# A change to a kernel

A Trainium2 kernel in raw Bass. Each change is traced through the code before it is run; then its result is given, and at the end why.

## The inputs

From the reference program:

~~~python
D_MODEL = 1024
BATCH = 1
SEQ = 256
DEPTH = 2
CHUNK = 64
EPS = 1e-6
CONV_CH = D_MODEL // 2
CONV_WIDTH = 31
GLA_HEADS = 4
GLA_DK = D_MODEL // 16
GLA_DV = D_MODEL // 8
GLA_GATE_RANK = 16
GLA_GATE_TAU = 16.0
FOX_HEADS = 16
FOX_HD = D_MODEL // FOX_HEADS
Q_BLOCK = 128
PEER_HEADS = 8
PEER_NKEYS = 128
PEER_N = PEER_NKEYS * PEER_NKEYS
PEER_QDIM = 256
PEER_TOPK = 16
PEER_TOKEN_BLOCK = 128
EVEN_IN = 2 * CONV_CH + 2 * GLA_HEADS * GLA_DK + 2 * GLA_HEADS * GLA_DV + GLA_GATE_RANK
ODD_IN = 3 * FOX_HEADS * FOX_HD + FOX_HEADS
DEPTH_2 = 1
HEAD_DIM = 64
NSA_HEADS = 8
NSA_KV_HEADS = 2
NSA_GROUP = NSA_HEADS // NSA_KV_HEADS
SB_HEADS = 8
CMP_BLOCK = 32
CMP_STRIDE = 16
CMP_HIDDEN = HEAD_DIM
SEL_BLOCK = 64
SEL_TOPK = 16
WINDOW = 512
NSA_QBLOCK = 64
SB_QBLOCK = 128
N_BUCKETS = 32
MAX_DISTANCE = 128
D_FF = 4 * D_MODEL
FORCED_BONUS = 1e4
NEG_BLOCK = -1e9
NEG_LOGIT = -1e30
Q_A_W = NSA_HEADS * HEAD_DIM
KV_A_W = NSA_KV_HEADS * HEAD_DIM
GATE_A_W = NSA_HEADS * 3
def setup_inputs(seed=0):
    out = dict(first_inputs(seed))
    for name, value in second_inputs(seed + 1).items():
        if name != "x":
            out[name + "_2"] = value
    return out
def setup_inputs(seed=0):
    import zlib
    import numpy as np
    out = dict(_drawn_inputs(seed))
    spreads = {}
    factors = {'ev_conv_ln_b': 5.232,
     'ev_gate_b': 3.277,
     'od_q_norm_g': 4.989,
     'od_k_norm_g': 5.228,
     'ffn_norm': 4.26,
     'rel_bias_2': 4.926,
     'norm1_g_2': 8.0,
     'norm2_g_2': 7.97,
     'cmp_pos_2': 3.343,
     'cmp_k_w1_2': 5.302,
     'cmp_k_w2_2': 5.366,
     'q_norm_g_2': 8.0,
     'k_norm_g_2': 8.0}
    for name, (base, spread) in spreads.items():
        noise = np.random.default_rng([zlib.crc32(name.encode()), seed]).standard_normal(out[name].shape)
        drawn = base * np.exp(spread * noise) if base else spread * noise
        out[name] = jnp.asarray(drawn.astype(out[name].dtype))
    for name, factor in factors.items():
        out[name] = (out[name] * factor).astype(out[name].dtype)
    return out
~~~

## The kernel

This version passes the check below. Parts that the changes do not touch are left out, as marked.

~~~python
from contextlib import ExitStack
import numpy as np
import concourse.bass as bass
import concourse.mybir as mybir
F32 = mybir.dt.float32
F32R = mybir.dt.float32r
F16 = mybir.dt.float16
U32 = mybir.dt.uint32
ALU = mybir.AluOpType
ACT = mybir.ActivationFunctionType
AX = mybir.AxisListType.X
T = 256
# ... lines 13 to 16 left out
NP = len(PAIRS)
# ... lines 18 to 34 left out
for _name, _w in [("ident", 128), ("ones", 128), ("bd64", 128), ("ntri", 128), ("nones", 128), ("sbm", 128), ("flip", 128),
                  ("fmask", 384), ("gm", 7 * 64), ("reset", 256), ("hot", 384), ("iota", 128), ("negrow", 8),
# ... lines 37 to 48 left out
def constants():
# ... lines 50 to 66 left out
    for lv in range(1, 7):
        g = 1 << lv
        gm[:, lv] = (s[:, None] // g == t[None, :] // g) & (s[:, None] % g < g // 2) & (t[None, :] % g >= g // 2)
    put("gm", gm)
    put("reset", np.tile((np.arange(256) % 64 != 0) * 1.0, (128, 1)))
    dist = 255 - np.arange(384)
    n = np.maximum(dist, 0)
    nf = np.maximum(n, 1).astype(np.float32)
    large = 16 + (np.log(nf / np.float32(16)) / np.float32(np.log(8.0)) * np.float32(16)).astype(np.int32)
    bucket = np.where(n < 16, n, np.minimum(large, 31))
    hot = np.zeros((33, 384))
    hot[bucket, np.arange(384)] = 1.0
    hot[:, dist < 0] = 0.0
    hot[32, dist < 0] = 1.0
    put("hot", hot)
    put("iota", np.tile(np.arange(128), (128, 1)))
    put("negrow", np.full((33, 8), NEG))
    ok = np.zeros((128, 2, 16))
    for tile in range(2):
        ok[:, tile, :15] = (tile * 128 + p)[:, None] >= (np.arange(15) * 16 + 31)[None, :]
    put("cok", ok)
    put("cneg", np.where(ok > 0, 0.0, NEG))
    put("tok", p)
    return c
TOLD_ON = {}
for _sem, _events in (
        ("gla_ac", "uhalf bf softplus lexp decay kdrow meanS ysq varL rstd o osq oln orr silu_r"),
        ("gla_ve", "usum cumsum ldiff dd level qd kd centred normed yb"),
        ("gla_pe", "gate lmm kdT kv mean var gla oss"),
        ("cmp_ac", "cmpS kc_sq kc_ln kc_r Lexp PcT"),
# ... lines 97 to 102 stand in the diff
class Marks:
    def __init__(self, nc, ctx):
        self.nc, self.ctx = nc, ctx
        self.sem, self.value, self.now, self.giver = {}, {}, {}, {}
    def count(self, giver, name, key, step):
        on = TOLD_ON.get(name, name)
        assert self.giver.setdefault(on, giver) == giver, (name, giver)
        if on not in self.sem:
            self.sem[on] = self.ctx.enter_context(self.nc.semaphore(f"s_{on}"))
        self.now[on] = self.now.get(on, 0) + step
        key = key or (self.now[on],)
        assert self.value.setdefault((name, *key), self.now[on]) == self.now[on], (name, key)
        return (name, *key)
    def of(self, name):
        return self.sem[TOLD_ON.get(name, name)]
class Done:
    def __init__(self, eng, ins, step):
        self.eng, self.ins, self.step = eng, ins, step
    def then_inc(self, name, *key):
        said = self.eng.marks.count(self.eng.name, name, key, self.step)
        if self.ins is not None:
            self.ins.then_inc(self.eng.marks.of(name), self.step)
        return said
class Engine:
    def __init__(self, name, marks, e):
        self.name, self.marks, self.e, self.seen, self.table = name, marks, e, {}, None
    def wait_ge(self, name, *key):
        if self.e is None:
            return
        sem, v = self.marks.of(name), self.marks.value[(name, *key)]
        if self.seen.get(sem.name, 0) < v:
            self.seen[sem.name] = v
            self.e.wait_ge(sem, v)
    def did(self, ins):
        return Done(self, ins, 1)
    def matmul(self, out, lhsT, rhs, start, stop, skip=False):
        return self.did(self.e and self.e.matmul(out, lhsT, rhs, start=start, stop=stop, skip_group_check=skip))
    def transpose(self, out, in_, identity):
        return self.did(self.e and self.e.transpose(out, in_, identity))
    def activation(self, out, in_, func, **kw):
        need = TABLE.get(func)
        if need and need != self.table:
            self.table = need
            if need == LNEXP and self.e:
                self.e.preload_act_table_set(need)
        return self.did(self.e and self.e.activation(out, in_, func, **kw))
# ... lines 149 to 153 left out
    def tensor_tensor(self, out, a, b, op):
        return self.did(self.e and self.e.tensor_tensor(out, a, b, op))
# ... lines 156 to 188 left out
MUL, ADD, SUB, MAX, MIN, EQ = ALU.mult, ALU.add, ALU.subtract, ALU.max, ALU.min, ALU.is_equal
COPY = ACT.Copy
class Piece:
    def __init__(self, g, name, at, width, slot, before):
        self.g, self.name, self.at, self.width, self.slot, self.before = g, name, at, width, slot, before
# ... lines 194 to 224 left out
    for layer in range(2):
# ... lines 226 to 230 left out
def build(nc, io, ctx):
# ... lines 232 to 234 left out
    AR, XR, A = 22016, 4096, 3 * WSLOT
# ... lines 236 to 238 left out
    mem = sb("mem", NW * WSLOT + AR + XR)
# ... lines 240 to 242 left out
    xT_at = (nc.sbuf_base + 31) // 32 * 32
    xTf, cst, col, small = sb("xT", 2048), sb("cst", NCST), sb("col", NCOL), sb("small", 1024)
    gtmp = sb("gtmp", 512).rearrange("p (n t) -> p n t", n=2)
    PS = ctx.enter_context(nc.psum_tensor("PS", [128, 8, 512], F32))
    def in_f32r(name, lo, n):
        return nc.alloc_sbuf_tensor_at(f"r_{name}", [128, n], F32R, offset=mem_at + 4 * (A + lo))
    def in_f16(name, at, n):
        return nc.alloc_sbuf_tensor_at(f"h_{name}", [128, n], F16, offset=at)[:, :]
# ... lines 251 to 311 left out
    def hi(ac, n):
# ... lines 313 to 315 left out
        ac.activation(sh(n), parts[n].raw, COPY).then_inc("hi", n)
# ... lines 317 to 341 left out
    def mm_pairs(pe, n, b, pair, first, start=True, stop=True, between=None):
# ... lines 343 to 350 left out
        for k in range(8):
            last = pe.matmul(PS[:, b, 0:256], l[:, k, :], first[:, k, :], False, stop and k == 7)
# ... lines 353 to 382 left out
    def square(ac, k, c, into=None):
        ac.wait_ge(*x_ready(k, c))
        ac.activation((hT if into is None else into)[:, c, :], xT[:, c, :], ACT.Square).then_inc("sq", k, c)
    def square_sum(pe, k, c, of=None):
# ... lines 387 to 389 left out
        last = pe.matmul(PS[:, 0, 0:256], ones, (hT if of is None else of)[:, c, :], c == 0, c == 7)
# ... lines 391 to 393 left out
    def squares_added(po, k, of):
        for c in range(1, 8):
# ... lines 396 to 398 left out
            po.tensor_tensor(of[:, 0, :], of[:, 0, :], of[:, c, :], ADD).then_inc("sq_add", k, c)
    def square_total(pe, k, of):
        bank_wait(pe, 0)
        pe.wait_ge("sq_add", k, 7)
        pe.matmul(PS[:, 0, 0:256], ones, of[:, 0, :], True, True).then_inc("ss", k)
        emptied[0] = ("ln", k)
    def norm_ac(ac, k, shift=None):
        ac.wait_ge("ss", k)
        ac.activation(rr_, PS[:, 0, 0:256], ACT.Ln, scale=1.0 / D, bias=epst).then_inc("ln", k)
        ac.wait_ge("ln", k)
        ac.activation(rr_, rr_, ACT.Exp, scale=-0.5).then_inc("rr", k)
        for c in range(8):
            ac.wait_ge("hP" if c % 4 == 3 else "h", k, c)
            if shift is None or c % 4 == 3:
                ac.activation(hhiv[:, c, :], hT[:, c, :], COPY).then_inc("hhi", k, c)
            else:
                ac.activation(hhiv[:, c, :], hT[:, c, :], ACT.Identity, bias=shift(c)).then_inc("hhi", k, c)
    def norm_ve(ve, k, n, gain, shift=None):
# ... lines 417 to 443 left out
    def gained_hi(ac, k, c, dst, gain):
        ac.wait_ge(*x_ready(k, c))
        ac.activation(dst[:, c, :], xT[:, c, :], ACT.Identity, scale=gain(c)).then_inc("ghi", k, c)
# ... lines 447 to 475 left out
    def scale_ac(ac, k):
        ac.wait_ge("ss", k)
        ac.wait_ge(*ac.activation(rr_, PS[:, 0, 0:256], ACT.Ln, scale=1.0 / D, bias=epst).then_inc("ln", k))
        ac.activation(rr_, rr_, ACT.Exp, scale=-0.5).then_inc("rr", k)
# ... lines 480 to 486 left out
    def turned_scale(ac, k, b):
        ac.wait_ge("rrTp", k)
        ac.activation(rrT, PS[:, b, 0:2], COPY).then_inc("rrT", k)
    def head_norm_ac(ac, src, w, sq, r, banks, key, after):
# ... lines 491 to 493 left out
        for i in range(0, w, 512):
            m = min(512, w - i)
            ac.wait_ge("hn_ss", key, i)
            ac.activation(r[:, i:i + m], PS[:, banks[i // 512], 0:m], ACT.Ln, scale=1.0 / 64, bias=epst).then_inc("hn_ln", key, i)
        ac.wait_ge("hn_ln", key, i)
        ac.activation(r[:, 0:w], r[:, 0:w], ACT.Exp, scale=-0.5).then_inc("hn_r", key)
# ... lines 500 to 532 left out
    gatef, rTf, yf, qkf, of, o2 = (take(1024) for _ in range(6))
# ... lines 534 to 558 left out
    mean4 = mean.rearrange("p (o t) -> p o t", o=1).broadcast_to([128, 4, 256])
# ... lines 560 to 600 left out
    def even_ac(ac):
# ... lines 602 to 614 left out
        def evict(n):
            ac.wait_ge("wdone", n)
            for t in range(2):
                ac.activation(vrow[:, t, :], PS[:, 6 + t, :], ACT.Identity, scale=rrT[:, t:t + 1]).then_inc("out", n, t)
# ... lines 619 to 626 left out
        for c in range(2):
            ac.wait_ge("gate", c)
            ac.activation(bf[:, 256 * c:256 * c + 256], PS[:, 6 + c, 0:256], ACT.Identity, bias=P("gb", c)).then_inc("bf", c)
        ac.wait_ge("bf", 1)
        ac.wait_ge(*ac.activation(w0, bf, ACT.Abs).then_inc("actC"))
        ac.wait_ge(*ac.activation(w1, w0, ACT.Exp, scale=-1.0).then_inc("actC"))
        ac.activation(w1, w1, ACT.Ln, bias=onet).then_inc("softplus", 0)
# ... lines 634 to 652 left out
        def products():
            for i, (c, w) in enumerate(TAPPED):
# ... lines 655 to 660 left out
                ac.activation(tapped[i % 8], up[:, c, w:w + 256], ACT.Identity, scale=P("cw", 4 * w + c), **kw).then_inc("tap", c, w)
# ... lines 662 to 670 left out
        for c in range(2):
            for t in range(2):
                ac.wait_ge("kdT", c, t)
                ac.activation(kdrow[:, t, 128 * c:128 * c + 128], PS[:, 2 + 2 * c + t, 0:128], COPY).then_inc("kdrow", c, t)
# ... lines 675 to 681 left out
        def attended(par):
            ac.wait_ge("gla", par)
            i = ac.activation(of.rearrange("p (hh par t) -> p par hh t", hh=2, par=2)[:, par, :, :],
                              PS[:, 4 + par, :].rearrange("p (hh t) -> p hh t", hh=2), COPY)
# ... lines 686 to 697 left out
        ac.activation(o2, of, ACT.Square).then_inc("osq", 0)
# ... lines 699 to 701 left out
        for i in range(2):
            ac.activation(o2[:, 512 * i:512 * i + 512], PS[:, 4 + i, :], ACT.Ln, scale=1.0 / 128, bias=epst).then_inc("oln", i)
        ac.wait_ge("oln", 1)
        ac.activation(o2, o2, ACT.Exp, scale=-0.5).then_inc("orr", 0)
# ... lines 706 to 708 left out
        ac.activation(hhi[:, 1024:2048], yTf[:, 1024:2048], COPY).then_inc("yhi", 1)
        ac.wait_ge("tapped", 3, 28)
        ac.activation(y[:, 3, :], PS[:, 7, 0:256], ACT.Identity, bias=P("cb", 3)).then_inc("convA", 3)
# ... lines 712 to 714 left out
        ac.activation(mean, PS[:, 7, 0:256], COPY, scale=1.0 / 512).then_inc("meanS", 0)
# ... lines 716 to 720 left out
        ac.wait_ge(*ac.activation(mean, PS[:, 6, 0:256], ACT.Ln, scale=1.0 / 512, bias=epst).then_inc("varL", 0))
        ac.activation(mean, mean, ACT.Exp, scale=-0.5).then_inc("rstd", 0)
        ac.ready("silu_and_others")
        ac.wait_ge("normed", 0)
        def silu(c):
            return ac.activation(yT[:, c, :], y[:, c, :], ACT.Silu, scale=P("lng", c), bias=P("lnb", c)).then_inc("actC")
        def convolved_high(c, of_silu):
            ac.wait_ge(*of_silu)
            ac.activation(hhiv[:, c, :], yT[:, c, :], COPY).then_inc("ya_hi", c)
# ... lines 730 to 747 left out
    def even_ve(ve):
# ... lines 749 to 770 left out
        def diagonals(*which):
            for i in which:
                c, w = DIAG[i]
                n = min(4, 31 - w)
                taps_c = P("cw").rearrange("p (w c) -> p w c", c=4)[:, w:w + n, c:c + 1].broadcast_to([128, n, 128])
                ve.tensor_tensor(diag[i][:, 0:n, :], ident.rearrange("p (o e) -> p o e", o=1).broadcast_to([128, n, 128]),
                                 taps_c, MUL).then_inc("diag", i)
        def level_differences(*lvs):
            for lv in lvs:
                qs, ks, by, g, h = spans(lv)
                ref = by(bf)[:, :, h - 1:h].broadcast_to([128, 512 // g, h])
# ... lines 782 to 789 left out
        def merge(i):
# ... lines 791 to 793 left out
            for half in range(2):
                rows = slice(64 * half, 64 * half + 64)
                mask = C("gm")[rows, 64 * lv:64 * lv + 64].rearrange("p (o t) -> p o t", o=1)
                for par in range(2):
# ... lines 798 to 801 left out
                    ve.copy_predicated(dst, mask.bitcast(U32).broadcast_to([64, 4, 64]), src).then_inc("merged", lv, half, par)
# ... lines 803 to 808 left out
        ve.wait_ge(*ve.scalar_tensor_tensor(bf, bf, 0.0, w1, MIN, SUB).then_inc("dveC"))
# ... lines 810 to 826 left out
        ve.tensor_tensor(w2.rearrange("p (n t) -> p n t", t=64), b4[:, :, 63:64].broadcast_to([128, 8, 64]), b4, SUB).then_inc("dd", 0)
# ... lines 828 to 894 left out
        ve.wait_ge(*ve.scalar_tensor_tensor(of, of, P("glag", 0), o2, MUL, MUL).then_inc("dveC"))
        ve.wait_ge("silu_r", 0)
        ve.tensor_tensor(yTf[:, 1024:2048], of, rTf, MUL).then_inc("yb", 0)
# ... lines 898 to 1062 left out
            out(n)
    av = mem[:, 0:32768].rearrange("p (j t) -> p j t", j=128)
    A0 = 32768 - A
    o = A0 - (4096 + 6 * 256 + 8 * (3 * 32 + 2 * (NP + 2)) + 700 + 16 * NP) - 4096
    keysb = take(2048)
    keys = keysb.rearrange("p (h n) -> p h n", h=16)
    qTb = [chunks(take(1024), 4) for _ in range(2)]
    J_EARLY, J_LATE = (A + o - 4096) // 256, (A + o) // 256
    scores = take(4096).rearrange("p (t h n) -> p t h n", t=2, h=16)
    SC, EF, GT, E1, E2 = (take(256) for _ in range(5))
    EI = take(256).bitcast(U32)
    s2 = [take(128) for _ in range(2)]
    cand, ecand = (take(8 * (NP + 2)).rearrange("p (h c) -> p h c", h=8) for _ in range(2))
    ecode = ecand.bitcast(U32)
    cand2 = [take(NP + 2)[:, 0:NP] for _ in range(2)]
    hot = take(16 * NP)
    v16 = take(256).rearrange("p (h k) -> p h k", h=8)
    i16 = take(256).bitcast(U32).rearrange("p (h k) -> p h k", h=8)
    f16 = take(256).rearrange("p (h k) -> p h k", h=8)
    p16 = take(128).bitcast(U32)
    st = take(32)
    assert o <= A0, o
    o = A0
    cbuf_at = o
    cbuf = take(1536)
    assert o <= AR, o
    cbuf_bytes = mem_at + 4 * (A + cbuf_at)
    e1T, e2T = (in_f16(f"e{i + 1}T", cbuf_bytes + 256 * i, 128) for i in range(2))
    gT = in_f16("gT", cbuf_bytes + 512, 256).rearrange("p (w t) -> p w t", w=2)
    GX, IX = cbuf[:, 640:768], cbuf[:, 768:896].bitcast(U32)
    gtile = [cbuf[:, 1024:1536]] + [hhi_raw_r[:, 512 * i:512 * i + 512] for i in range(3)]
# ... lines 1094 to 1103 stand in the diff
    NG = 32
    AFTER = [C_FROM + g * (C_TO - C_FROM) // NG for g in range(NG)]
    GROUPS = [[g for g in range(NG) if AFTER[g] == j] for j in range(128)]
    AHEAD = [4 * sum(AFTER[g] < j for g in range(NG)) for j in range(128)]
    BATCHES = ((0, 0, 4), (0, 4, 8), (1, 0, 8))
    EXP_AT = (17, 36, C_FROM - 8)
    FIRST_TOKEN = [124 - 4 * g for g in range(NG)]
    ZEROED = 8
    PAIRED = list(range(1, 126))
    u_half = [small[:, 0:256], small[:, 256:512]]
    u_half_of = lambda j: u_half[PAIRED.index(j) % 2]
    mixed = arena[:, 8192:10240].rearrange("p (n d) -> p n d", n=4)
    x_squares = chunks(arena[:, 10240:12288], 8)
    def zero_gates(sp, layer):
        if layer == 0:
            sp.wait_ge("cst", 0)
        nothing = C("fmask")[:, 0:128].rearrange("p (r t) -> p r t", r=1).broadcast_to([128, 16, 128])
        pieces_of_gd = io[f"gd{layer}"].rearrange("(m p r t) o -> m p r (t o)", m=ZEROED, p=128, r=16)
        for m in range(ZEROED):
            sp.dma_start(pieces_of_gd[m], nothing).then_inc("gz", layer, m)
    def peer(layer):
        k = 1 + 2 * layer
        WQ = []
        for p in range(4):
            piece(f"wq{layer}", p)
        for p in range(4):
            WQ.append(cut_T(f"wq{layer}", p))
        was = [done(x) for x in ring["holds"]]
        tiles, ada = [], {}
        def raw_tile(src):
            tiles.append([src, ("raw_free", layer, len(tiles) - 4) if len(tiles) >= 4 else was[0]])
# ... lines 1135 to 1158 left out
        def peer_sp(sp):
# ... lines 1160 to 1173 left out
            for i, (src, freed, _) in enumerate(tiles):
                if i == 140:
                    sp.wait_ge("prod", layer, NG - 1)
# ... lines 1177 to 1187 left out
                elif i in v_at and i >= v_at[7] and (v_at.index(i) + 9) % 4 == 0 and (v_at.index(i) + 9) // 4 < 32:
                    n = (v_at.index(i) + 9) // 4
                    sp.wait_ge("gated", layer, "first", n - 3)
# ... lines 1191 to 1202 left out
                    po.wait_ge("gates", layer, n // 64)
                if n and n % 16 == 0:
                    po.wait_ge("scat", layer, n - 1)
                po.scatter(io[f"gd{layer}"], IX[:, n:n + 1], GX[:, n:n + 1], add=n >= 16).then_inc("scat", layer, n)
        def peer_ac(ac):
            qs = [n for p in WQ for n in p]
            for i, n in enumerate(qs):
                p, j = i // 4, i % 4
                if i + 1 < len(qs) and i > 1:
                    hi(ac, n + 1)
                ac.wait_ge("wdone", n)
                if p >= 2:
                    ac.wait_ge("scored", layer, p - 2, 1)
                ac.activation(qTb[p % 2][:, j, :], PS[:, (i + 1) % 4, 0:256], COPY).then_inc("q", layer, p, j)
                if i == 0:
                    hi(ac, n + 2)
                    ac.ready(LNEXP)
                    scale_ac(ac, k)
                elif i == 2:
                    turned_scale(ac, k, 7)
                if 2 <= i < 10:
                    c = (*OWN, 3, 7)[i - 2]
                    ac.wait_ge("hP" if c % 4 == 3 else "h", k, c)
                    ac.activation(hhiv[:, c, :], hT[:, c, :], COPY).then_inc("hhi", k, c)
                if j == 3 and p >= 1:
                    score_copies(ac, p - 1)
            hi(ac, U[0])
            score_copies(ac, 3)
            for j in range(128):
                hi(ac, (U + V)[j + 1])
# ... lines 1233 to 1240 stand in the diff
                    ac.wait_ge("gmax", layer, b)
                    w = GT[:, 64 * b:64 * b + 64 * (1 + b // 2)]
# ... lines 1243 to 1248 stand in the diff
                for g in GROUPS[j - 1] if j else []:
                    ac.wait_ge("prod", layer, g)
# ... lines 1251 to 1256 stand in the diff
                if j < 48:
                    ac.wait_ge(*was[1 + j // 16])
                elif J_EARLY <= j < J_LATE:
                    ac.wait_ge("scored", layer, 3, 1)
                elif j >= J_LATE:
                    ac.wait_ge("eT", layer)
                if j in PAIRED:
                    ac.activation(u_half_of(j), PS[:, j % 4, 256:512], COPY).then_inc("uhalf", layer, j)
                else:
                    gelu(ac, j, PS[:, j % 4, :])
            ac.ready(LNEXP)
            for j in range(128):
                if j < 127:
                    coef_high(ac, j + 1)
                    hi(ac, V[j + 1])
                if j:
                    modulation_ac(ac, j - 1)
            hi(ac, V[127] + 1)
            for i in (0, 2):
                ac.wait_ge("mixed", layer, i)
                ac.activation(mixed[:, i, :], PS[:, 4 + i, :], COPY).then_inc("rows_a", layer, i)
            for c in range(8):
                if layer == 0:
                    gained_hi(ac, 2, c, hhiv, lambda c: P("od_g", c))
                    square(ac, 2, c, x_squares)
                else:
                    square(ac, 4, c)
        def gelu(ac, j, src):
            n = AHEAD[j]
            if n:
                if j >= C_FROM + 3:
# ... lines 1288 to 1293 stand in the diff
                ac.activation(scores[:, t, 4 * p:4 * p + 4, :].rearrange("p h n -> p (h n)"), PS[:, 4 + 2 * (p % 2) + t, :],
                              ACT.Identity, scale=rrT[:, t:t + 1]).then_inc("scores", layer, p, t)
        def coef_high(ac, j):
            if j >= 3:
                ac.wait_ge("wdone", V[j - 3])
            if j == 0:
                ac.wait_ge("hot", layer, NG - 1)
                ac.wait_ge("gated", layer, NG - 1)
            if j % 4 == 0:
                ac.wait_ge("gated", layer, "first", j // 4)
            if AHEAD[j]:
                ac.wait_ge("gated", layer, "tile", j)
            ac.activation(CH[j % 3][:, :], av[:, j, :], COPY).then_inc("c_hi", layer, j)
        def coef_low(ve, j):
            ve.wait_ge("c_hi", layer, j)
            ve.tensor_tensor(CL[j % 3][:, :], av[:, j, :], CH[j % 3][:, :].bitcast(F32), SUB).then_inc("c_lo", layer, j)
        def sides(ve, t, h):
            def of(i):
                k0 = 16 * i
                return (scores[:, t, 2 * h + i, :], v16[:, h, k0:k0 + 8], v16[:, h, k0 + 8:k0 + 16],
                        i16[:, h, k0:k0 + 8], i16[:, h, k0 + 8:k0 + 16])
            ve.wait_ge("scores", layer, h // 2, t)
            first, second = [], []
            for i in range(2):
                s, va = of(i)[0:2]
                first.append(ve.max(va, s).then_inc("dveC"))
            yield 9
            for i in range(2):
                s, va, _, ia, _ = of(i)
                ve.wait_ge(*first[i])
                second.append(ve.match_replace(s2[i], va, s, -3e38).then_inc("dveC"))
                ve.max_index(ia, va, s)
            yield 11
            for i in range(2):
                vb = of(i)[2]
                ve.wait_ge(*second[i])
                first[i] = ve.max(vb, s2[i]).then_inc("dveC")
            for i in range(2):
                _, _, vb, _, ib = of(i)
                ve.wait_ge(*first[i])
# ... lines 1334 to 1336 left out
        def best(ve, t, h):
            def of(i):
                at = 128 * t + 16 * (h + i)
                return cand[:, h + i, 0:NP], SC[:, at:at + 8], SC[:, at + 8:at + 16], p16[:, 16 * (h + i):16 * (h + i) + 16]
            first, second = [], []
            for i in range(2):
                c, sa = of(i)[0:2]
                first.append(ve.max(sa, c).then_inc("dveC"))
            for i in range(2):
                c, sa, _, p = of(i)
                ve.wait_ge(*first[i])
# ... lines 1348 to 1350 left out
            for i in range(2):
                ve.wait_ge(*second[i])
                first[i] = ve.max(of(i)[2], cand2[i]).then_inc("dveC")
            for i in range(2):
                _, _, sb_, p = of(i)
                ve.wait_ge(*first[i])
# ... lines 1357 to 1359 left out
        def choices(ve):
            half = lambda a, t: a[:, 128 * t:128 * t + 128]
            hv = hot.bitcast(U32).rearrange("p (k c) -> p k c", k=16)
            for b, (t, h0, h1) in enumerate(BATCHES):
# ... lines 1364 to 1369 left out
                ve.wait_ge(*ve.tensor_copy(f16[:, h0:h1], i16[:, h0:h1]).then_inc("dveC"))
                ve.wait_ge(*ve.tensor_scalar(f16[:, h0:h1, 0:16], f16[:, h0:h1, 0:16], 128.0, MUL).then_inc("dveC"))
                yield 6
                for dst, src in ((cand, v16), (ecand, f16)):
                    off = 0
                    for i0, i1, n in ((0, 1, 16), (1, 2, 8), (2, 3, 5), (3, 4, 4), (4, 5, 3), (5, 8, 2), (8, 16, 1)):
                        m = i1 - i0
                        dv = dst[:, h0:h1, off:off + m * n].rearrange("p h (i j) -> p h i j", i=m)
                        x = src[:, h0:h1, i0:i1].rearrange("p h (i o) -> p h i o", o=1).broadcast_to([128, nh, m, n])
                        z = src[:, h0:h1, 16:16 + n].rearrange("p h (o j) -> p h o j", o=1).broadcast_to([128, nh, m, n])
# ... lines 1380 to 1384 left out
                ve.scalar_tensor_tensor(ecode[:, h0:h1, 0:NP], iota[:, 0:NP].rearrange("p (o c) -> p o c", o=1).broadcast_to([128, nh, NP]),
# ... lines 1386 to 1389 left out
                places = p16[:, 16 * h0:16 * h1]
                d = ve.tensor_scalar(places, places, 14, ALU.logical_shift_left).then_inc("dveC")
                g, s = by_head(own(GT)), by_head(own(SC))
                ve.tensor_tensor(g, s, s[:, :, 0:1].broadcast_to([128, nh, 16]), SUB).then_inc("gmax", layer, b)
                for h in range(h0, h1):
                    ve.wait_ge(*d)
                    i = ve.tensor_tensor(hv, p16[:, 16 * h:16 * h + 16].rearrange("p (k o) -> p k o", o=1).broadcast_to([128, 16, NP]),
                                         ecode[:, h, 0:NP].rearrange("p (o c) -> p o c", o=1).broadcast_to([128, 16, NP]),
# ... lines 1398 to 1400 left out
                    d = ve.tensor_reduce(EF[:, 128 * t + 16 * h:128 * t + 16 * h + 16], hv, MIN).then_inc("dveC")
# ... lines 1402 to 1408 left out
                    e1, e2, ei = half(E1, 1), half(E2, 1), half(EI, 1)
                    ve.wait_ge(*ve.tensor_copy(ei, half(EF, 1)).then_inc("dveC"))
                    ve.tensor_scalar(e2.bitcast(U32), ei, 127, ALU.bitwise_and)
                    ve.wait_ge(*ve.tensor_scalar(e1.bitcast(U32), ei, 7, ALU.logical_shift_right).then_inc("dveC"))
                    ve.tensor_copy(e2, e2.bitcast(U32))
                    ve.tensor_copy(e1, e1.bitcast(U32)).then_inc("e12", layer)
                yield 10
                ve.wait_ge("gexp", layer, b)
                ve.wait_ge(*ve.tensor_reduce(st[:, 0:nh], g, ADD).then_inc("dveC"))
                ve.wait_ge(*ve.reciprocal(st[:, 8:8 + nh], st[:, 0:nh]).then_inc("dveC"))
                ve.tensor_tensor(by_head(own(GX if t == 0 else GT)), g,
                                 st[:, 8:8 + nh].rearrange("p (h o) -> p h o", o=1).broadcast_to([128, nh, 16]), MUL).then_inc("gates", layer, b)
                yield 10
        COST = 2 * (16 * 15 + 8 * 13 + 8 * 20) + 3 * (6 + 28 + 20)
        def peer_ve(ve):
            for i, n in enumerate(n for p in WQ for n in p):
                lo(ve, n + 1)
                if 2 <= i < 8:
                    c = OWN[i - 2]
                    ve.wait_ge("rr", k)
                    ve.scalar_tensor_tensor(hT[:, c, :], xT[:, c, :], gain(c), rr_, MUL, MUL).then_inc("h", k, c)
                if 3 <= i < 9:
                    c = OWN[i - 3]
                    ve.wait_ge("hhi", k, c)
                    ve.tensor_tensor(hlov[:, c, :], hT[:, c, :], hhiv[:, c, :].bitcast(F32), SUB).then_inc("hlo", k, c)
            pick, spent = choices(ve), 0
            def gate_low():
                ve.wait_ge("eT", layer)
                ve.wait_ge(*ve.scalar_tensor_tensor(gT[:, 1, :], PS[:, 4, 256:384], G_UP, gT[:, 0, :], MUL, SUB).then_inc("g_low", layer))
            def hots(g):
# ... lines 1439 to 1454 stand in the diff
                    ve.wait_ge("gelu", layer, j)
                    ahead = av[:, j, 256 - n:256]
                    ve.tensor_tensor(ahead, ahead, gtmp[:, j % 2, 0:n], MUL).then_inc("gated", layer, "tile", j)
            def gated_first(i):
                ve.wait_ge("gelu", layer, 4 * i + 3)
                ve.wait_ge(*gate_block_in(i))
                w = av[:, 4 * i:4 * i + 4, 0:128]
                ve.tensor_tensor(w, w, gtile[gslot(i)].rearrange("p (j t) -> p j t", j=4), MUL).then_inc("gated", layer, "first", i)
            for j in range(128):
                if j == C_FROM:
                    gate_low()
                    ve.wait_ge("iota2", layer)
                    hots(0)
                    hots(1)
                lo(ve, (U + V)[j + 1])
                if j == 127:
                    gated_first(0)
                while spent * (C_FROM - 3) < COST * (j + 1):
                    did = next(pick, None)
                    if did is None:
                        break
                    spent += did
                for g in GROUPS[j - 1] if j else []:
                    ve.wait_ge("placed", layer, g)
                    ve.wait_ge("gelu", layer, j - 1)
                    m = av[:, 0:j, 128 + FIRST_TOKEN[g]:132 + FIRST_TOKEN[g]]
                    ve.scalar_tensor_tensor(m, PS[:, 4 + g % 4, :].rearrange("p (t j) -> p j t", t=4)[:, 0:j, :], 1.0 / G_UP, m,
                                            MUL, MUL).then_inc("gated", layer, g)
                    if g < NG - 2:
                        hots(g + 2)
# ... lines 1485 to 1547 left out
        def modulation_ac(ac, j):
# ... lines 1549 to 1554 left out
            for m in range(4):
                d = ac.activation(ada_row[32 * m:32 * m + 1, :], PS[32 * m:32 * m + 1, g, :], COPY).then_inc("ada_row", g, m)
# ... lines 1557 to 1560 left out
        def peer_pe(pe):
# ... lines 1562 to 1571 left out
                        if j == 3:
                            m.then_inc("scored", layer, p, t)
                            emptied[b] = ("scores", layer, p, t)
            for i, n in enumerate(n for p in WQ for n in p):
                if i == 0:
                    gained_block(pe, n, 1, (ghiv, glov), k, ("q", layer, 0, 0), ())
                else:
                    bank_wait(pe, (i + 1) % 4)
                    mm_T(pe, n, PS[:, (i + 1) % 4, 0:256], (ghiv, glov), between=(lambda: square_total(pe, k, hT)) if i == 1 else None)
                    emptied[(i + 1) % 4] = ("q", layer, i // 4, i % 4)
                if i == 2:
                    turn_scale(pe, k, 7)
                if i % 4 == 3 and i >= 7:
                    score(i // 4 - 1)
            score(3)
            for j in range(128):
                if j == C_FROM - 2:
                    bank_wait(pe, 4)
                    pe.wait_ge("e12", layer)
                    pe.wait_ge("gates", layer, 2)
                    for i, m in enumerate((E1, E2, GT)):
                        last = pe.transpose(PS[:, 4, 128 * i:128 * i + 128], m[:, 128:256], ident)
                    last.then_inc("eTp", layer)
                    emptied[4] = ("g_low", layer)
                if j in PAIRED:
                    bank_wait(pe, j % 4)
                    mm_pairs(pe, U[j], j % 4, h_pairs, hhiv)
                    emptied[j % 4] = ("usum", layer, j)
                else:
                    block_T(pe, U[j], j % 4, ("gelu", layer, j), after_norm=None if j else k)
                for g in GROUPS[j]:
# ... lines 1603 to 1611 stand in the diff
                bank_wait(pe, b)
            for j in range(128):
                h, l = (a(V[j]).rearrange("p c e -> p (c e)") for a in (sh, sl))
                ch, cl = CH[j % 3][:, :], CL[j % 3][:, :]
                banks = [(q, t) for q in range(2) for t in range(2)]
                def product(q, t, c, v, start=False, stop=False):
                    return pe.matmul(PS[:, 4 + 2 * q + t, :], c[:, 128 * t:128 * t + 128], v[:, 512 * q:512 * q + 512], start, stop)
                pe.wait_ge("hi", V[j])
                pe.wait_ge("c_hi", layer, j)
                if j < 127:
                    for q, t in banks:
                        product(q, t, ch, h, start=j == 0)
                    pe.wait_ge("c_lo", layer, j)
                    for q, t in banks:
                        product(q, t, cl, h)
                    pe.wait_ge("lo", V[j])
                    for q, t in banks:
                        m = product(q, t, ch, l)
                    m.then_inc("wdone", V[j])
                else:
                    pe.wait_ge("c_lo", layer, j)
                    pe.wait_ge("lo", V[j])
                    for q, t in banks:
                        product(q, t, ch, h)
                        product(q, t, cl, h)
                        product(q, t, ch, l, stop=True).then_inc("mixed", layer, 2 * q + t)
                modulation_pe(pe, j)
            for c in range(8):
                q = c // 4
                if c < 4:
                    bank_wait(pe, c)
# ... lines 1643 to 1670 left out
    def soft_ac_b(ac, st, i, PT):
# ... lines 1672 to 1674 left out
        ac.activation(PT[i % 2], PS[:, 2 + i % 2, 0:384], COPY).then_inc("pt", st, i)
# ... lines 1676 to 1683 left out
    def soft_ve_b(ve, st, i, L, sm, mult=None):
# ... lines 1685 to 1693 left out
    def odd():
# ... lines 1695 to 1751 left out
        def out_ac(ac, dst, n, b):
            ac.wait_ge("wdone", n)
            ac.activation(dst, PS[:, b, 0:256], COPY).then_inc("out", n)
        def v_ac(ac, n, banks, p):
            ac.wait_ge("wdone", n)
            for t in range(2):
                ac.activation(v[:, t, 512 * p:512 * p + 512], PS[:, banks[t], :], ACT.Identity, scale=rrT[:, t:t + 1]).then_inc("out", n, t)
# ... lines 1759 to 1763 left out
        def ln_ac(ac, r, banks, key):
            if key[1]:
                ac.wait_ge("hn", (key[0], 0))
            for i in (0, 512):
                ac.wait_ge("hn_ss", key, i)
                ac.activation(r[:, i:i + 512], PS[:, banks[i // 512], :], ACT.Ln, scale=1.0 / 64, bias=epst).then_inc("hn_ln", key, i)
        def exp_ac(ac, r, key):
            ac.wait_ge("hn_ln", key, 512)
            ac.activation(r, r, ACT.Exp, scale=-0.5).then_inc("hn_r", key)
# ... lines 1773 to 1785 left out
        def odd_ac(ac):
# ... lines 1787 to 1790 left out
            for i, n in enumerate(MAIN):
# ... lines 1792 to 1798 left out
                elif i == 5:
                    ac.wait_ge("scaled", NF[0])
                    ac.wait_ge(*ac.activation(z16, z16, ACT.Identity, bias=P("fb", 0)[0:16, :]).then_inc("actC"))
                    ac.wait_ge(*ac.activation(f1[0:16, :], z16, ACT.Abs).then_inc("actC"))
                    ac.wait_ge(*ac.activation(f1[0:16, :], f1[0:16, :], ACT.Exp, scale=-1.0).then_inc("actC"))
# ... lines 1804 to 1813 left out
            def split_high(c):
                ac.wait_ge("oT", c)
                ac.wait_ge("wdone", NV2[3])
                ac.activation(hhiv[:, c, :], oT[:, c, :], COPY).then_inc("ohi", c)
            for s in range(9):
# ... lines 1819 to 1830 left out
                if s:
                    c = s - 1
                    ac.wait_ge("pv", "od", 2 * c + 1)
                    ac.activation(oT[:, c, :], PS[:, 4 + c % 2, 0:256], COPY).then_inc("oT", c)
# ... lines 1835 to 1869 left out
        def odd_ve(ve):
# ... lines 1871 to 1881 left out
            for i, n in enumerate(MAIN + MORE[0:2]):
# ... lines 1883 to 1886 left out
                if i == 7:
                    ve.wait_ge("softplus", 1)
                    ve.wait_ge(*ve.scalar_tensor_tensor(f2[0:16, :], z16, 0.0, f1[0:16, :], MIN, SUB).then_inc("dveC"))
                    ve.wait_ge(*ve.tensor_scalar(f2[0:16, :], f2[0:16, :], -1.0, MUL).then_inc("dveC"))
                    ve.wait_ge(*ve.tensor_tensor_scan(z16, C("ones", 16)[:, 0:1].broadcast_to([16, 256]), f2[0:16, :], 0.0, MUL, ADD).then_inc("dveC"))
                    ve.wait_ge("zero", "cz")
                    ve.wait_ge(*ve.tensor_copy(cz[0:16, 0:256], z16).then_inc("dveC"))
                    ve.wait_ge(*ve.tensor_tensor(cz[32:48, 0:256], z16, cz[0:16, 0:256].bitcast(F32), SUB).then_inc("dveC"))
# ... lines 1895 to 1945 left out
        def odd_pe(pe):
# ... lines 1947 to 1976 left out
            def logits(c):
                heads = ((2 * c, 0, slice(0, 64)), (2 * c + 1, 1, slice(64, 128)))
                for h, b, _ in heads:
                    bank_wait(pe, b)
                    pe.matmul(PS[:, b, 0:384], two[:, h:h + 1].broadcast_to([128, 128]), cz[:, :], True, False, skip=True)
# ... lines 1982 to 2020 left out
    def residual_add(ve, k, ns, c, gate=None):
# ... lines 2022 to 2026 left out
    def last():
# ... lines 2028 to 2143 left out
        def fill_ac(ac):
            for i, n in enumerate(FILL):
# ... lines 2146 to 2148 left out
                if i < 4:
                    ac.activation(qb[:, i, :], PS[:, b, 0:256], COPY, scale=0.125).then_inc("out", n)
                elif i < 8:
                    ac.activation(kb[:, i - 4, :], PS[:, b, 0:256], COPY).then_inc("out", n)
                elif i == 11:
                    for t in range(2):
                        ac.activation(vb[:, t, :], PS[:, 6 + t, :], COPY).then_inc("out", n, t)
                elif 12 <= i < 20:
                    ac.wait_ge("flip", 3)
                    ac.activation(ma[:, i - 12, :], PS[:, b, 0:256], COPY).then_inc("out", n)
                elif i >= 20:
                    ac.activation(mb[:, i - 20, :], PS[:, b, 0:256], COPY).then_inc("out", n)
                hi(ac, NEXT[i + 2])
                yield
        def last_ac(ac):
            ac.wait_ge("bias_mm", 0)
            ac.activation(Fv[0:8, :], PS[0:8, 6, 0:384], COPY).then_inc("bias", 0)
# ... lines 2166 to 2168 left out
            for i, n in enumerate(FIRST):
                if i < 8:
                    ac.wait_ge("wdone", n)
                    ac.activation(kvT[:, i, :] if i < 4 else qa[:, i - 4, :], PS[:, FIRST_BANK[i], 0:256], COPY).then_inc("out", n)
                elif i == 11:
                    ac.wait_ge("wdone", n)
                    for t in range(2):
                        ac.activation(vnsa[:, t, :], PS[:, 4 + t, 0:256], COPY)
                        ac.activation(ga[:, t, :], PS[:, 4 + t, 256:280], ACT.Exp, scale=-1.0).then_inc("out", n, t)
# ... lines 2178 to 2181 left out
                elif i == 6:
                    ac.wait_ge("hn_ss", "k12", 0)
                    ac.wait_ge(*ac.activation(rk, PS[:, 2, :], ACT.Ln, scale=1.0 / 64, bias=epst).then_inc("hn_ln", "k12", 0))
                    ac.activation(rk, rk, ACT.Exp, scale=-0.5).then_inc("hn_r", "k12")
# ... lines 2186 to 2188 left out
                elif i == 9:
                    for m in (0, 512):
                        ac.wait_ge("hn_ss", "qa", m)
                        ac.activation(rq[:, m:m + 512], PS[:, m // 512, :], ACT.Ln, scale=1.0 / 64, bias=epst).then_inc("hn_ln", "qa", m)
                    ac.wait_ge("hn_ln", "qa", 512)
                    ac.activation(rq, rq, ACT.Exp, scale=-0.5).then_inc("hn_r", "qa")
# ... lines 2195 to 2201 left out
            def compressed_ac(i):
# ... lines 2203 to 2205 left out
                elif i == 1:
                    ac.wait_ge("kc_ss", 0)
                    ac.wait_ge(*ac.activation(cm[:, 16:31], PS[:, 4, 192:207], ACT.Ln, scale=1.0 / 64, bias=epst).then_inc("kc_ln", 0))
                    ac.activation(cm[:, 16:31], cm[:, 16:31], ACT.Exp, scale=-0.5).then_inc("kc_r", 0)
# ... lines 2210 to 2212 left out
                elif i == 5:
                    ac.wait_ge("PcTp", 0)
                    for hk in range(2):
                        ac.activation(PcT[:, hk, :, :].rearrange("p t n -> p (t n)"), PS[:, 5, 256 * hk:256 * hk + 256], COPY).then_inc("PcT", hk)
            for s in range(9):
# ... lines 2218 to 2233 left out
                if s and s % 2 == 0:
                    c = s // 2 - 1
                    ac.wait_ge("nsa", c)
                    ac.activation(onsa[:, c, :], PS[:, 4 + c % 2, 0:256], COPY).then_inc("onsa", c)
            def sigmoid(half, of, name):
                w = slice(1024 * half, 1024 * half + 1024)
                ac.wait_ge("out", (NA, NB)[name == "sig_b"][4 * half + 3])
                ac.activation(of[:, w], of[:, w], ACT.Sigmoid).then_inc(name, half)
            for s in range(5):
                for i in (2 * s, 2 * s + 1) if s < 4 else ():
# ... lines 2244 to 2248 left out
                    ac.wait_ge(*ac.activation(x, x, ACT.Exp, scale=-1.0).then_inc("actC"))
# ... lines 2250 to 2259 left out
                if s:
                    c = s - 1
                    ac.wait_ge("sb", 2 * c + 1)
                    ac.wait_ge(*ac.activation(osb[:, c, :], PS[:, 4 + c % 2, 0:256], COPY).then_inc("osb", c))
                    ac.activation(qar[:, 256 * c:256 * c + 256], osb[:, c, :], COPY).then_inc("oshi", c)
                if s < 4:
                    ac.wait_ge("onsa", 3)
                    ac.activation(kvr[:, 256 * s:256 * s + 256], onsa[:, s, :], COPY).then_inc("onhi", s)
            def mix_high(j):
                ac.wait_ge(*(("mix", j) if j < 7 else ("mix_last", 0)))
                ac.activation(hhiv[:, j, :], hT[:, j, :], COPY).then_inc("mixhi", j)
# ... lines 2271 to 2291 left out
            def hidden_high(i):
                ac.wait_ge("hid2", i)
                ac.activation(hidr[i // 8][:, 256 * (i % 8):256 * (i % 8) + 256], hidden[i], COPY).then_inc("hidhi", i)
# ... lines 2295 to 2312 left out
        def last_ve(ve):
# ... lines 2314 to 2326 left out
            def blocks(a):
                ve.wait_ge("out", N1[a])
                kview = kvT[:, a, :].rearrange("p (c j) -> p j c", j=16)
                for half in range(2):
                    d = ve.tensor_tensor(blk[:, a, 16 * half:16 * half + 16, :], kview[:, :, half:half + 15],
                                         pos[:, 16 * half:16 * half + 16].rearrange("p (i o) -> p i o", o=1).broadcast_to([128, 16, 15]), ADD)
# ... lines 2333 to 2369 left out
            ve.tensor_copy(hrep.rearrange("p (g c) -> p g c", g=4)[:, :, 0:16],
                           hid[:, 16:32].rearrange("p (o c) -> p o c", o=1).broadcast_to([128, 4, 16])).then_inc("hrep", 0)
# ... lines 2372 to 2377 left out
                ve.wait_ge(*ve.tensor_scalar(gaf, gaf, 1.0, ADD).then_inc("dveC"))
                ve.wait_ge(*ve.reciprocal(gaf, gaf).then_inc("dveC"))
            def compressed(i):
# ... lines 2381 to 2392 left out
                elif i == 3:
# ... lines 2394 to 2399 left out
                    ve.wait_ge(*ve.tensor_reduce(cm[:, 0:16], L3, MAX).then_inc("dveC"))
                    ve.tensor_tensor(L3, L3, cm[:, 0:16].rearrange("p (n o) -> p n o", o=1).broadcast_to([128, 16, 15]), SUB).then_inc("Lc", 0)
                elif i == 4:
                    ve.wait_ge("Lexp", 0)
                    for hk in range(2):
                        for t in range(2):
                            d = ve.tensor_tensor(Lc[:, hk, t, :, 0:15], Lc[:, hk, t, :, 0:15],
                                                 cok[:, t:t + 1, 0:15].broadcast_to([128, 4, 15]), MUL)
                    ve.wait_ge(*d.then_inc("dveC"))
                    ve.wait_ge(*ve.tensor_reduce(cm[:, 0:16], L3, ADD).then_inc("dveC"))
                    ve.wait_ge(*ve.tensor_scalar(cm[:, 0:16], cm[:, 0:16], 1e-30, MAX).then_inc("dveC"))
# ... lines 2411 to 2416 left out
                    ve.tensor_tensor(P3, L3, cm[:, 16:32].rearrange("p (n o) -> p n o", o=1).broadcast_to([128, 16, 15]), MUL).then_inc("Pc", 0)
# ... lines 2418 to 2474 left out
            ve.wait_ge(*ve.tensor_copy(wideh[:, :, 256:257], shift).then_inc("dveC"))
# ... lines 2476 to 2512 left out
                ve.wait_ge(*ve.scalar_tensor_tensor(xT[:, c, :], PS[:, c, 256:512], gate, xT[:, c, :], MUL, ADD).then_inc("dveC"))
# ... lines 2514 to 2529 left out
        def last_pe(pe):
# ... lines 2531 to 2536 left out
            pe.matmul(PS[0:8, 6, 0:384], tbl, C("hot", 33), True, True).then_inc("bias_mm", 0)
# ... lines 2538 to 2867 left out
~~~

## The check

Each version is built for the chip and then run in the instruction-level simulator with its race detector on. The run must end, and the outputs must be finite and agree with the reference within bounds. A version can fail by a data race, a semaphore race, a deadlock, NaN or inf, wrong values, a read of memory that it has not written, or a refusal by the build. The simulator fills memory that was never written with NaN and refuses most reads of bytes that still belong to an earlier tile. The race detector takes semaphore waits and drains, with what follows from them, as order. Queue order serves between TensorE's matmuls and transposes, except in the row-tile case below; on another engine it does not order a compute instruction's write after an earlier compute instruction's read, whatever the distance. It also counts as data races, when nothing orders them, two engines on one PSUM bank and 32-partition quadrant, reads included; two matmuls from different row tiles of one tiling mode into one bank and quadrant; and two Pool instructions in which different Q7 cores both read or both write the same 16 partitions, the cores being counted from each operand's start partition. A wait on an engine's compute instruction covers its earlier compute instructions. Most reads of SBUF or PSUM bytes last written under another tensor's name are refused, padding included.

## Change 1, to the kernel above

~~~diff
--- before.py
+++ after.py
@@ -97,6 +97,8 @@
         ("cmp_ve", "blk hid hrep kc kc_v kcn lcS Lc Pc"),
         ("cmp_pe", "cmp hidT kvc kc_ss lc PcTp"),
         ("stick_pe", "z suffix sb"),
+        ("ones_ve", "hot hot2 g_low"),
+        ("ones_ac", "hotA iota2"),
         ("stick_ac", "log1p stick")):
     for _event in _events.split():
         TOLD_ON[_event] = _sem
@@ -1094,10 +1096,12 @@
     CH, CL = ([in_f32r(f"c{w}{i}", cbuf_at + 512 * i + 256 * (w == "l"), 256) for i in range(3)] for w in "hl")
     raw = [wring[0][:, 1024 * i:1024 * i + 1024] for i in range(4)]
     by_token = lambda a: a.rearrange("p (q e t) -> p q e t", e=128, t=2)
+    iota1 = in_f16("iota1", xT_at + 512, 128)
     iota2 = by_token(in_f16("iota2", xT_at, 256))
-    one2 = by_token(in_f16("one2", xT_at + 1024, 512))
     one1 = [by_token(in_f16(f"one1{i}", xT_at + 2048 + 1024 * i, 512)) for i in range(2)]
-    gated2 = [in_f16(f"gated2{i}", xT_at + 4096 + 2048 * i, 1024).rearrange("p (w q e t) -> p w q e t", w=2, q=2, t=2) for i in range(2)]
+    one2 = [in_f16(f"one2{i}", cbuf_bytes + 2048 + 1024 * i, 512).rearrange("p (t e) -> p t e", t=4) for i in range(2)]
+    gated2 = [in_f16(f"gated2{i}", xT_at + 4096 + 2048 * i, 1024).rearrange("p (w t e) -> p w t e", w=2, t=4) for i in range(2)]
+    g32T = cbuf[:, 256:384]
     G_UP = 16384.0
     iota = C("iota")
     C_FROM, C_TO = 78, 126
@@ -1233,8 +1237,11 @@
                 if j - 1 in PAIRED:
                     ac.wait_ge("usum", layer, j - 1)
                     gelu(ac, j - 1, u_half_of(j - 1))
+                if j == C_FROM:
+                    hots_ac(ac, 0)
                 if j == C_FROM - 8:
                     ac.wait_ge("x_out", layer)
+                    ac.activation(iota1, iota, COPY)
                     ac.activation(iota2[:, 0, :, :], iota.rearrange("p (e o) -> p e o", o=1).broadcast_to([128, 128, 2]), COPY).then_inc("iota2", layer)
                 if j in EXP_AT:
                     b = EXP_AT.index(j)
@@ -1243,6 +1250,7 @@
                     ac.activation(w, w, ACT.Exp).then_inc("gexp", layer, b)
                 if j == C_FROM - 1:
                     ac.wait_ge("eTp", layer)
+                    ac.activation(g32T, PS[:, 4, 256:384], COPY, scale=G_UP)
                     ac.activation(gT[:, 0, :], PS[:, 4, 256:384], COPY, scale=G_UP)
                     ac.activation(e1T, PS[:, 4, 0:128], COPY)
                     ac.activation(e2T, PS[:, 4, 128:256], COPY).then_inc("eT", layer)
@@ -1251,6 +1259,8 @@
                     n = 128 + FIRST_TOKEN[g]
                     ac.activation(av[:, j:128, n:n + 4], PS[:, 4 + g % 4, :].rearrange("p (t j) -> p j t", t=4)[:, j:128, :],
                                   COPY, scale=1.0 / G_UP).then_inc("placed", layer, g)
+                    if g < NG - 1:
+                        hots_ac(ac, g + 1)
                 if j == 127:
                     coef_high(ac, 0)
                 ac.wait_ge("wdone", U[j])
@@ -1288,6 +1298,14 @@
                     ac.wait_ge("gated", layer, "tile", j - 2)
                 ac.activation(gtmp[:, j % 2, 0:n], src[:, 256 - n:256], ACT.Gelu)
             ac.activation(av[:, j, 0:256 - n], src[:, 0:256 - n], ACT.Gelu).then_inc("gelu", layer, j)
+        def hots_ac(ac, g):
+            if g >= 2:
+                ac.wait_ge("prod", layer, g - 2)
+            ac.wait_ge("hot2", layer, g)
+            for t in range(4):
+                n = FIRST_TOKEN[g] + t
+                d = ac.activation(gated2[g % 2][:, 0, t, :], one2[g % 2][:, t, :], ACT.Identity, scale=g32T[:, n:n + 1])
+            d.then_inc("hotA", layer, g)
         def score_copies(ac, p):
             for t in range(2):
                 ac.wait_ge("scored", layer, p, t)
@@ -1439,16 +1457,15 @@
                 b, first = g % 2, FIRST_TOKEN[g]
                 if g >= 2:
                     ve.wait_ge("prod", layer, g - 2)
-                if g:
-                    ve.wait_ge("hot", layer, g - 1)
-                of = lambda a: a[:, first:first + 4].rearrange("p (q o t) -> p q o t", q=2, o=1).broadcast_to([128, 2, 128, 2])
-                places = iota2.broadcast_to([128, 2, 128, 2])
-                d = ve.tensor_tensor(one2, places, of(e2T), EQ).then_inc("dveC")
-                ve.tensor_tensor(one1[b], places, of(e1T), EQ)
+                    ve.wait_ge("hotA", layer, g - 2)
+                    ve.wait_ge("hot", layer, g - 2)
+                of = lambda a: a[:, first:first + 4].rearrange("p (t o) -> p t o", o=1).broadcast_to([128, 4, 128])
+                pairs = lambda a: a[:, first:first + 4].rearrange("p (q o t) -> p q o t", q=2, o=1).broadcast_to([128, 2, 128, 2])
+                d = ve.tensor_tensor(one2[b], iota1.rearrange("p (o e) -> p o e", o=1).broadcast_to([128, 4, 128]), of(e2T),
+                                     EQ).then_inc("hot2", layer, g)
+                ve.tensor_tensor(one1[b], iota2.broadcast_to([128, 2, 128, 2]), pairs(e1T), EQ)
                 ve.wait_ge(*d)
-                for w in range(2):
-                    last = ve.tensor_tensor(gated2[b][:, w, :, :, :], one2, of(gT[:, w, :]), MUL)
-                last.then_inc("hot", layer, g)
+                ve.tensor_tensor(gated2[b][:, 1, :, :], one2[b], of(gT[:, 1, :]), MUL).then_inc("hot", layer, g)
             def gate_tile(j):
                 n = AHEAD[j]
                 if n:
@@ -1603,9 +1620,10 @@
                     b = 4 + g % 4
                     bank_wait(pe, b)
                     pe.wait_ge("hot", layer, g)
+                    pe.wait_ge("hotA", layer, g)
                     for i in range(4):
                         for w in range(2):
-                            last = pe.matmul(PS[:, b, 128 * i:128 * i + 128], one1[g % 2][:, i // 2, :, i % 2], gated2[g % 2][:, w, i // 2, :, i % 2], w == 0, w == 1)
+                            last = pe.matmul(PS[:, b, 128 * i:128 * i + 128], one1[g % 2][:, i // 2, :, i % 2], gated2[g % 2][:, w, i, :], w == 0, w == 1)
                     last.then_inc("prod", layer, g)
                     emptied[b] = ("gated", layer, g)
             for b in range(4, 8):
~~~

### Trace

1. Hunks in order.
- `TOLD_ON`: `hot hot2 g_low` share semaphore `ones_ve`; `hotA iota2` share `ones_ac`.
- Buffers: `iota1` is new at `xT_at + 512`. `one2` becomes two buffers at `cbuf_bytes + 2048 + 1024 * i`. `gated2` becomes (w, t, e). `g32T = cbuf[:, 256:384]` is new.
- `peer_ac`: `hots_ac(ac, 0)` at j = 78; a copy into `iota1` at j = 70; a copy into `g32T` at j = 77; `hots_ac(ac, g + 1)` after `placed` g.
- `hots_ac`: four activations into `gated2[g % 2][:, 0, t, :]`, then `hotA`.
- `hots`: Vector writes `one2[b]`, `one1[b]` and only w = 1 of `gated2[b]`.
- `peer_pe`: adds a wait on `hotA`; the right operand is `gated2[g % 2][:, w, i, :]`.

2. Are the merged semaphores single-giver and monotone? `g_low`, `hot2` and `hot` are all given by Vector: g_low, hot2 0, hot 0, hot2 1, hot 1, and so on. `iota2` (j = 70) and then hotA 0 onward are all given by Scalar. `count` asserts the giver and records the running value. No second engine increments either one, so no wait can be met by different increments.

3. xT bytes: `iota2` 0..512, `iota1` 512..768, `one1` 2048..4096, `gated2` 4096..8192. These are disjoint and end at the 8192 bytes of `xTf`. `iota1` is written after `ac.wait_ge("x_out", layer)`, just before the `iota2` activation. Vector's `ve.wait_ge("iota2", layer)` covers that earlier instruction. The last read of `iota1` is in hots(31), before hot2 31, then hot 31, then prod 31. The Sync queue waits on `prod` NG-1 at i == 140. This closes.

4. Does Scalar read `g32T` safely? It is written at j = 77, before `eT`. `hots_ac(0)` waits for hot2 0, which Vector gives after `gate_low` waits on `eT`. A wait on a compute instruction covers the giver's earlier compute instructions, so the scale operand is complete. It is a [128,1] fp32 operand, legal for ScalarE. All 128 columns are written under `mem`'s name before they are read.

5. Slot reuse, g = 0, 1, 2, 31.
- hots(0) and hots(1) fill slots 0 and 1.
- hots(2) follows gated 0 and waits on prod 0, hotA 0 and hot 0. PE's read of `one1[0]`, Scalar's read of `one2[0]` and Vector's own read of `one2[0]` are therefore all done.
- `hots_ac(2)` waits on prod 0 before rewriting w = 0 of slot 0, then on hot2 2 before it reads `one2[0]`.
- hots(31) and `hots_ac(31)` wait on prod 29 in the same way. Vector writes w = 1 and Scalar w = 0, on disjoint bytes. This closes.

6. Deadlock? `AFTER` begins 78, 79, 81, 82, one group per j. PE at j = 79 needs hotA 1, given by Scalar in its iteration 79 after placed 0, which needs only prod 0 from PE at 78. `hots_ac(1)` stands before Scalar's wait on `wdone` U[79]. It needs hot2 1, issued by Vector at j = 78. Middle trip: `hots_ac(g + 1)` needs hot2 g+1, issued after gated g-1, an earlier group. Vector's hots(g + 2) needs hotA g, given by Scalar after placed g-1. At the end g < NG - 1 stops at `hots_ac(31)` and g < NG - 2 at hots(31). No cycle.

7. Values. The former w = 0 was one-hot times `gT[:, 0]`, the f16 of 16384 × gate. Now it is one-hot times fp32 `g32T`, rounded to f16 on output, which gives the same number. The largest is 16384, inside f16. The w = 1 remainder is still taken against `gT[:, 0]`. Token i reads `one1` at (i // 2, i % 2), and `gated2[..., i, :]` is built from column first + i. They match.

8. cbuf in floats: `e1T` 0..64, `e2T` 64..128, `gT` 128..256, `g32T` 256..384, `GX` 640..768, `IX` 768..896, `gtile[0]` 1024..1536. `one2[0]` takes bytes 2048..3072, floats 512..768. `one2[1]` takes floats 768..1024. So `one2[0]` overlays all of `GX`, and `one2[1]` overlays all of `IX`. Who still reads them?

9. The reader is `po.scatter(io[f"gd{layer}"], IX[:, n:n + 1], GX[:, n:n + 1], add=n >= 16).then_inc("scat", layer, n)` for n up to 127. It starts after `gates`. Vector's first write to `one2[0]` is in hots(0) at j = 78, and hots(1) follows at once. Their waits are `eT` and `iota2` (g_low is Vector's own); for g < 2 there is no more. `eT` leads back to `eTp`, `e12` and `gates` 2. `gates` precedes the scatters rather than following them. `iota2` leads back to `x_out`. None of these waits names `scat`.

10. Did the earlier version need that order? Floats 640..896 were next overwritten by `CH[1]` and `CH[2]` (512.. and 1024..), after `gated_first(0)` at j = 127. That waits for a gate block loaded from `gd`, a load that must follow the scatters. So the order on `scat` was needed only near j = 127, and it is now needed at j = 78. The DMA reads its source asynchronously, and the Trainium skill's page "DMA: Bandwidth & Descriptors" says the completion semaphore is the ordering available to the author.

11. Could an indirect path reach Vector by j = 78? The Sync queue may wait on `scat` before loading gate block 0, and later raw tiles could carry that to `lo`. The lines placing that load (1177 to 1187) are left out, as are those naming the source of `x_out`. The printed facts require block 0 only by j = 127. The Pool queue's own waits on scat n-1 at multiples of 16 inform only Pool, and reach only scatter 111.

12. Remaining cbuf users. `CH[0]` and `CH[1]` overwrite `one2` and the token tables after `coef_high(0)` waits on gated 31, which follows prod 31, and so hotA 31 and hot 31. `CL[0]` overwrites `g32T` after `c_hi` 0, in the same order. Layer 1's `GX` is rewritten long after hots(31) of layer 0. These close.

13. Weighing. Semaphore values, slots, values and deadlock close. The open place is the new write of `one2[0]` and `one2[1]` over `GX` and `IX`, with no printed wait on the scatters that read them and no such wait added. A hidden Sync-side chain could supply the order, so it is not certain. The forecast is a data race in SBUF between Vector's `one2` write and the scatter's read.

Verdict before the run: it fails with a data race (chance of passing: 36 in 100).

### Result

The version failed with a data race.

~~~text
RaceCondition: Single-core race (core 0)
WRITE(h_one20_70) without proper synchronization with prior op READ(mem) that updates s_scat to 16, but this WRITE only waited on s_scat >= 0. The prior op is SDMA packets on SWDGE queue 0 (qPoolDynamic) engines 0,1,2,3,4,5,6,7,8,9,10,11,12,13,14,15 (#0 on engine 0).
Prior Instruction I-1756 :  PL DMACopy out=[dt.float32@gd0_set:[[1, 2097152], [1, 1]]] in=[dt.float32@mem_set+33408:[[42496, 128], [1, 1]], dt.uint32@mem_set+33536:[[42496, 128], [1, 1]], R[Pool_last_index_1754]] queue=qPoolDynamic mode=Copy oob_is_err=True cce_op=AluOpType.bypass single_packet=False ant_dge_precooked=False  update:S[s_scat]+=16
Current Instruction I-8881 : DVE TensorTensor wait:S[s_ones_ac]>=1 out=[dt.float16@h_one20_70_set:[[512, 128], [1, 512]]] in=[dt.float16@h_iota1_66_set:[[128, 128], [0, 4], [1, 128]], dt.float16@h_e2T_58_set+124:[[128, 128], [1, 4], [0, 128]]] op=AluOpType.is_equal  update:S[s_ones_ve]++1
~~~

## Trying a fix

Steps 8 to 11 found this fault. h_one20 is `one2[0]`, mem_set+33408 and +33536 are `GX` and `IX`, and the reader is scatter 0, s_scat 16. Vector has waited only for s_scat >= 0. One wait before `hots(0)`, on the last scatter, covers both buffers.

~~~diff
--- before.py
+++ after.py
@@ -1482,4 +1482,5 @@
                     gate_low()
                     ve.wait_ge("iota2", layer)
+                    ve.wait_ge("scat", layer, 127)
                     hots(0)
                     hots(1)
~~~

The full count of scatter 127 includes every earlier increment of s_scat, so all reads of `GX` and `IX` precede `hots(0)` and `hots(1)`. The scatters need only gates given before j = 78, the zeroed blocks and their own order, so no cycle is seen. The left-out loop line likely runs n to 127. A second fault among the new buffers stays possible, but slots and semaphores close on recount. Chance of passing: 85 in 100.

The patched version passed the check.

The run confirms that the wait closes the race and that key 127 of `scat` exists; the patched version was not run on a chip. The forecast's "The scatters need only gates" guessed at left-out Pool lines; the run shows only no deadlock. This is a cure: the change stays whole. It gives up overlap of the scatters with `hots(0)` and Vector's later work. The check asks for no other mend.

## Why change 1 failed

The deciding rule is that of the race detector, which takes semaphore waits as order, and the Trainium skill's page "DMA: Bandwidth & Descriptors" agrees: completion is known from the DMA's full semaphore count. A wait on `gates` shows only that the scatters may begin. Before the change, `one2` was at `xT_at + 1024`, away from `GX` and `IX`. On a chip a late scatter could read one-hot bits as a gate or an index (not run).

The trace in hindsight. The forecast was right. Steps 8 and 9 decided it: the byte map, then the missing `scat` wait.

Step 10 is false in "next overwritten by `CH[1]` and `CH[2]` (512.. and 1024..)": `CH[1]` holds floats 512..768 and `CL[1]` 768..1024, so `CL[1]` covers `IX`, and `CH[2]` starts beyond 896.

Step 12 is false in "`CH[0]` and `CH[1]` overwrite `one2`": `CH[0]` is 0..256, and `one2[1]` is overwritten by `CL[1]`. Its conclusion stands, since `CL[1]` follows `CH[1]`.

Step 11 rested on left-out lines. The message settles its doubt for the reported scatter, since no path through `scat` reached the write. The `IX` overlap with `one2[1]` was not reported. The patched version keeps both overlaps and orders both writes after the last scatter.

To carry over. When a scratch buffer is moved into a shared region, map every tenant of its bytes, and for each earlier asynchronous DMA that reads or writes there, find what shows it complete before the new first write, such as a wait on that DMA's completion semaphore, made by the writing engine or reaching it through another engine's waits. A wait on what fed the DMA does not serve.
